# A change to a kernel

A Trainium2 kernel in raw Bass. Each change is traced through the code before it is run; then its result is given, and at the end why.

## The inputs

From the reference program:

~~~python
D_MODEL = 2048
BATCH = 1
SEQ = 256
DEPTH = 1
GRID_W = 64
CTX_LEN = 256
EPS = 1e-6
F32 = jnp.float32
SSD_D_INNER = 2048
SSD_HEADDIM = 64
SSD_HEADS = SSD_D_INNER // SSD_HEADDIM
SSD_GROUPS = 4
SSD_STATE = 128
SSD_CHUNK = 128
SSD_CONV = 5
SSD_GN = SSD_GROUPS * SSD_STATE
SSD_XBC = SSD_D_INNER + 2 * SSD_GN
HY_WIDTH = 2048
HY_ORDER = 2
HY_SHORT = 3
HY_EMB = 33
HY_BANDS = (HY_EMB - 1) // 2
HY_FILTER_HIDDEN = 64
HY_DECAY_TARGET = 1e-2
HY_FAST_DECAY_PCT = 0.3
HY_SLOW_DECAY_PCT = 1.5
N_BRANCH = 2
COL_Z = 0
COL_XBC = COL_Z + SSD_D_INNER
COL_DT = COL_XBC + SSD_XBC
COL_HY = COL_DT + 2 * SSD_HEADS
COL_GATE = COL_HY + (HY_ORDER + 1) * HY_WIDTH
IN_COLS = COL_GATE + N_BRANCH * D_MODEL
MOE_GROUPS = 4
MOE_PER_GROUP = 4
MOE_EXPERTS = MOE_GROUPS * MOE_PER_GROUP
MOE_HIDDEN = 512
MOE_TOPK = 2
kernel_name = 'hybrid_ssd_hyena_hmoe_dit_block'
~~~

The reference program's inputs, by name, type and shape:

~~~text
x: float32 [1, 256, 2048]
c: float32 [1, 2048]
ctx: float32 [1, 256, 2048]
c_ctx: float32 [2048]
ada_w: float32 [1, 2048, 12288]
ada_b: float32 [1, 12288]
norm1_g: float32 [1, 2048]
w_in: float32 [1, 2048, 15424]
ssd_conv_w: float32 [1, 5, 3072]
ssd_conv_b: float32 [1, 3072]
ssd_dt_bias: float32 [1, 2, 32]
ssd_a_log: float32 [1, 2, 32]
ssd_d: float32 [1, 32]
ssd_norm_g: float32 [1, 2048]
w_ssd_out: float32 [1, 2048, 2048]
hy_conv_w: float32 [1, 3, 6144]
hy_conv_b: float32 [1, 6144]
hy_f_w1: float32 [1, 33, 64]
hy_f_b1: float32 [1, 64]
hy_f_freq1: float32 [1, 64]
hy_f_w2: float32 [1, 64, 64]
hy_f_b2: float32 [1, 64]
hy_f_freq2: float32 [1, 64]
hy_f_w3: float32 [1, 64, 8192]
hy_bias: float32 [1, 2, 2048]
w_hy_out: float32 [1, 2048, 2048]
gate_b: float32 [1, 4096]
w_o: float32 [1, 2048, 2048]
norm2_g: float32 [1, 2048]
moe_w_rg: float32 [1, 2048, 4]
moe_b_rg: float32 [1, 4]
moe_w_re: float32 [1, 2048, 16]
moe_b_re: float32 [1, 16]
moe_w_gate: float32 [1, 16, 2048, 512]
moe_w_up: float32 [1, 16, 2048, 512]
moe_w_down: float32 [1, 16, 512, 2048]
final_g: float32 [2048]
~~~

## The kernel

This version passes the check below. Parts that the changes do not touch are left out, as marked.

~~~python
import math
from contextlib import ExitStack
import numpy as np
import concourse.bass as bass
from concourse import mybir
F32 = mybir.dt.float32
F32R = mybir.dt.float32r
ACT = mybir.ActivationFunctionType
ALU = mybir.AluOpType
AX_X = mybir.AxisListType.X
ds = bass.ds
P = 128
D = 2048
# ... lines 14 to 19 left out
HEADS, HDIM, GROUPS, STATE, CONV = 32, 64, 4, 128, 5
GH = HEADS // GROUPS
GC = GH * HDIM
# ... lines 23 to 31 left out
MG = EXPERTS // PER
SUB = 1024
RAW, HL = 8, 4
# ... lines 35 to 68 left out
    at = L / 2 - 0.5 - n
# ... lines 70 to 81 left out
class Steps:
    def __init__(self, sem):
        self.sem, self.base, self.i, self.per, self.local = sem, 0, None, 0, 0
# ... lines 85 to 88 left out
    def at(self, back=0):
# ... lines 90 to 93 left out
    def enter(self, i, per, start=0):
        self.base, self.local, self.i, self.per = self.base + self.local - start * per, 0, i, per
    def leave(self, end):
        assert self.local == self.per, (self.local, self.per)
        self.base, self.local, self.i = self.base + end * self.per, 0, None
# ... lines 99 to 102 left out
class Stream:
    def __init__(self, k, sem):
        self.k, self.done = k, 0
        self.full = [sem(f"raw_full{s}") for s in range(RAW)]
        self.w_used, self.hi_ready, self.lo_ready = sem("w_used"), sem("hi_ready"), sem("lo_ready")
        self.base = 0
    def slot(self, j, a):
        return self.k.raw[:, j % RAW, :].rearrange("p (a n) -> p a n", a=a)
    def hi(self, j, a):
        return self.k.w_hi[:, j % HL, :].rearrange("p (a n) -> p a n", a=a)
    def lo(self, j, a):
        return self.k.w_lo[:, j % HL, :].rearrange("p (a n) -> p a n", a=a)
    def load(self, sp, j, src):
        sp.dma_start(self.slot(j, src.shape[1]), src).then_inc(self.full[j % RAW], 16)
    def wait_full(self, eng, i, per, j):
        eng.wait_ge(self.full[j % RAW], i * (16 * per // RAW) + 16 * (self.done // RAW + j // RAW + 1))
    def feed(self, sp, iters, per, src, used, following, start=0):
        base = self.base if used is self.lo_ready else 0
        def one(i, last):
            for j in range(per):
                if last and j + RAW >= per and following is None:
                    continue
                sp.wait_ge(used, i * per + (j + 1 + base))
                if j + RAW < per:
                    self.load(sp, j, src(i, j + RAW))
                elif last:
                    self.load(sp, j, following(j + RAW - per))
                else:
                    self.load(sp, j, src(i + 1, j + RAW - per))
        if iters > 1:
            with sp.Fori(start, iters - 1) as i:
                one(i, False)
        one(iters - 1, True)
    def split_hi(self, act, i, per, j):
        self.wait_full(act, i, per, j)
        act.wait_ge(self.w_used, i * per + (j + 1 + self.base))
        act.activation(self.k.w_hi[:, j % HL, :], self.k.raw[:, j % RAW, :], ACT.Copy).then_inc(self.hi_ready, 1)
    def split_lo(self, dve, i, per, j):
        dve.wait_ge(self.hi_ready, i * per + (j + 1 + self.base))
        dve.tensor_tensor(self.k.w_lo[:, j % HL, :], self.k.raw[:, j % RAW, :],
                          self.k.w_hi[:, j % HL, :].bitcast(F32), ALU.subtract).then_inc(self.lo_ready, 1)
# ... lines 144 to 147 left out
def build(nc, io, consts):
    ctx = ExitStack()
    with ctx:
# ... lines 151 to 153 left out
        def place(name, shape, dt=F32, at=None):
            size = -(-4 * int(np.prod(shape[1:])) // 32) * 32
            where = addr[0] if at is None else at
            t = nc.alloc_sbuf_tensor_at(name, list(shape), dt, offset=where)
            assert where + size <= end, (name, where + size - end)
            if at is None:
                addr[0] += size
            k.where[name] = (where, where + size)
            return t
        def after(name):
            return k.where[name][1]
        def sem(name):
            return ctx.enter_context(nc.semaphore(name))
# ... lines 167 to 173 stand in the diff
        k.w_hi = place("w_hi", [P, HL, SUB], F32R)
        k.w_lo = place("w_lo", [P, HL, SUB], F32R)
        h_both = place("h", [P, 2, 2, KT, L], F32R)
        k.h_hi, k.h_lo = h_both[:, 0], h_both[:, 1]
        for part, name in enumerate(("h_hi", "h_lo")):
            start = k.where["h"][0] + part * 4 * 2 * KT * L
            k.where[name] = (start, start + 4 * 2 * KT * L)
        k.tri = place("tri", [P, 6, P])
        k.ident, k.upper, k.lower, k.below, k.above, k.ones = (k.tri[:, n, :] for n in range(6))
        k.vcol = place("vcol", [P, VEC_SLOTS * P])
        k.modc = place("modc", [P, 2, KT, 2])
        k.cpad = place("cpad", [P, KT, 32])
# ... lines 186 to 188 left out
        st = Stream(k, sem)
# ... lines 190 to 192 left out
        ada_w = wview(io["ada_w"][0])
        w_in = wview(io["w_in"][0])
        def ada_src(i, j):
            return ada_w[:, j // 2:j // 2 + 1, ds(i * D + (j % 2) * SUB, SUB)]
        def ada_strips(pe, bank, j, w):
            kt = j // 2
            for n in range(2):
                strip = 2 * (j % 2) + n
                mm = pe.matmul(bank[32 * strip:32 * strip + 32, :], k.cpad[:, kt, :], w[:, 0, n * 512:(n + 1) * 512],
                               start=(kt == 0), stop=(kt == KT - 1))
            return mm
        def col_src(w, c0, cols_per_iter, i, j):
            cb, q = j // 4, j % 4
            return w[:, 4 * q:4 * q + 4, ds(i * cols_per_iter + c0 + cb * 256, 256)]
        def row_src(w, c0, cols_per_iter, i, j):
            cb, q = j // 8, j % 8
            return w[:, 2 * q:2 * q + 2, ds(i * cols_per_iter + c0 + cb * 512, 512)]
        def xbc_src(i, j):
            return col_src(w_in, COL_XBC, 512, i, j)
        def z_src(i, j):
            return row_src(w_in, 0, GC, i, j)
# ... lines 214 to 222 left out
        full = place("p1_full", [P, 4, 512], at=k.where["p1_toks"][0])
        xt = place("p1_xt", [P, 2, KT, L], at=k.where["h_lo"][0])
        k.xb = place("xb", [P, 4, XB], at=free)
        k.ct = place("ct", [P, GROUPS, L], at=after("xb"))
        k.xbc_act = place("xbc_act", [P, 4, 512], at=after("ct"))
        wdt = place("wdt", [P, KT, 2 * HEADS], at=after("xbc_act"))
        wdt_s = place("p1_wdt_s", [P, KT, P], F32R, at=after("wdt"))
        assert after("p1_farg") <= k.where["wdt"][0]
# ... lines 231 to 239 stand in the diff
        FIRST1 = (0, 2, 6, 10, 14)
        LAST1 = len(TILES1) - 1
# ... lines 242 to 252 left out
        def first_src(n):
            kind, g, j = order1[n]
# ... lines 255 to 264 left out
        with nc.Block() as block:
            @block.sync
            def _(sp):
# ... lines 268 to 283 left out
                for n in range(RAW, len(order1) + RAW):
                    kind, g, j = order1[n - RAW]
# ... lines 286 to 306 left out
            def _(pe):
# ... lines 308 to 343 left out
                def project(kt):
                    m, kk = kt // 2, kt % 2
# ... lines 346 to 349 left out
                    for c in range(4):
                        cols = slice(c * P, (c + 1) * P)
# ... lines 352 to 359 left out
                def second_layer():
# ... lines 361 to 365 left out
                    mm.then_inc(s.h1mm, 1)
                mods(0, 0, 4)
                pe.wait_ge(s.norm, 4)
# ... lines 369 to 383 left out
                mm.then_inc(s.h1mm, 1)
# ... lines 385 to 387 left out
                for kt in range(12, 16):
                    tokens(kt)
# ... lines 390 to 397 stand in the diff
                project(1)
                columns(1)
# ... lines 400 to 402 left out
                for g in (2, 3):
                    first = FIRST1[g]
# ... lines 405 to 419 left out
            def _(act):
                own = Steps(s.act)
                def slab_high(m):
                    n = place1[PROJ, m, 0]
                    act.wait_ge(st.full[n % RAW], 16 * (n // RAW + 1))
                    act.wait_ge(st.w_used, m + 1)
                    act.activation(k.w_hi[:, m % HL, :], k.raw[:, n % RAW, :], ACT.Copy).then_inc(st.hi_ready, 1)
                def highs(g):
                    act.wait_ge(s.mod, 2 * g + 2)
                    for kt in range(FIRST1[g], FIRST1[g] + TILES1[g]):
# ... lines 430 to 432 left out
                        ins.then_inc(s.hi, 1)
                act.wait_ge(s.cols, 3)
                act.activation(k.cpad[:, :, 0:2].rearrange("p kt v -> p v kt"),
                               k.vcol[:, VEC_AT["c"]:VEC_AT["c"] + 2 * KT].rearrange("p (v kt) -> p v kt", v=2),
                               ACT.Silu).then_inc(s.cact, 1)
                act.wait_ge(s.in_tok, 16)
                for t in range(4):
                    if t == 2:
                        act.wait_ge(s.in_ctx, 16)
                    if t:
                        act.wait_ge(own.sem, own.at())
                    own.inc(act.activation(junk[:], toks[:, t, :], ACT.Square,
                                           accum_out=k.small[:, t:t + 1]))
# ... lines 446 to 452 stand in the diff
                                   ACT.Copy).then_inc(s.xt, 1)
                    if kt == 7:
                        slab_high(0)
                act.wait_ge(s.xt, KT)
                for g in range(LAST1 + 1):
                    highs(g)
                    if g in (0, 3):
                        act.wait_ge(s.h1arg, 2 if g else 1)
                        act.activation(k.hmid[:], farg[:, 0, :], ACT.Sin).then_inc(s.hm, 1)
# ... lines 462 to 467 left out
            def _(dve):
                own = k.own
                dve.memset(k.cpad[:], 0.0).then_inc(s.cols, 1)
                dve.wait_ge(s.in_c, 48)
                dve.tensor_reduce(strip_sum, k.ident.rearrange("p (n m) -> p m n", m=32)[:, 0:2, :], AX_X,
                                  ALU.add).then_inc(s.cols, 1)
                dve.wait_ge(s.colT, 1)
                dve.tensor_copy(k.vcol[:, 0:2 * KT], k.psum[4][:, 0:2 * KT]).then_inc(s.cols, 1)
                def slab_low(m):
                    n = place1[PROJ, m, 0]
                    dve.wait_ge(st.hi_ready, m + 1)
# ... lines 479 to 485 left out
                def sine_argument(bank, b, freq):
# ... lines 487 to 497 left out
                    dve.sem_inc(s.h1arg, 1)
                dve.wait_ge(s.act, 4)
                dve.tensor_scalar(k.small[:, 4:8], k.small[:, 0:4], 1.0 / D, EPS, ALU.mult,
                                  ALU.add).then_inc(s.norm, 1)
                dve.wait_ge(s.norm, 2)
# ... lines 503 to 505 left out
                    own.own(dve, ins)
                dve.sem_inc(s.norm, 2)
# ... lines 508 to 516 stand in the diff
                slab_low(0)
                bias = k.vcol[:, VEC_AT["ada_b"]:VEC_AT["ada_b"] + 2 * KT].rearrange("p (h kt) -> p h kt", h=2)
                gain = k.vcol[:, VEC_AT["norm1_g"]:VEC_AT["norm1_g"] + KT]
                def mod_columns(g):
                    dve.wait_ge(s.mT, g + 1)
                    if g == 0:
                        dve.wait_ge(s.cols, 4)
# ... lines 524 to 533 left out
                def modulated(kt):
                    if kt >= 4:
                        dve.wait_ge(s.lo, kt - 3)
                    for v in range(2):
                        dve.tensor_scalar(full[:, kt % 4, v * L:(v + 1) * L], xt[:, v, kt, :],
                                          k.modc[:, 1, kt, v:v + 1], k.modc[:, 0, kt, v:v + 1],
                                          ALU.mult, ALU.add).then_inc(s.fulls, 1)
                def lows(kt):
                    dve.wait_ge(s.fulls, 2 * kt + 2)
                    dve.wait_ge(s.hi, kt + 1)
                    dve.tensor_tensor(k.h_lo[:, :, kt, :], full[:, kt % 4, :].rearrange("p (v n) -> p v n", v=2),
                                      k.h_hi[:, :, kt, :].bitcast(F32), ALU.subtract).then_inc(s.lo, 1)
                dve.wait_ge(s.xt, KT)
                for g in range(LAST1 + 1):
                    if g == 2:
                        dve.wait_ge(s.h1mm, 2)
# ... lines 550 to 560 left out
                for j in range(AHEAD):
                    st.split_lo(dve, 1, 8, j)
        pad = place("p2_pad", [P, 2, XPAD + CPAD], at=after("wdt"))
        acc = place("p2_acc", [P, 2, CH_XC], at=after("p2_pad"))
        dtr = place("p3_dt", [P, 4, 64], at=after("wdt") + 6 * 4 * GC)
        adr = place("p3_ad", [P, 4, 64], at=after("p3_dt"))
        bc = place("p3_bc", [P, 5, HEADS], at=after("p3_ad"))
        assert after("p2_acc") <= k.where["p3_dt"][0]
        halves = place("p2_halves", [P, 64], at=after("p3_bc"))
# ... lines 570 to 581 stand in the diff
                sp.dma_start(bc[:, 0:2, :], io["ssd_dt_bias"].rearrange("a b h -> a (b h)")[0]
                             .partition_broadcast(P).rearrange("p (b h) -> p b h", b=2)).then_inc(s.bc, 16)
# ... lines 584 to 594 stand in the diff
                def step_tokens():
                    pe.wait_ge(s.zeroed, 2)
                    pe.wait_ge(s.dt_sb, 1)
# ... lines 598 to 600 left out
                    mm.then_inc(s.dt_tok, 1)
                def decay_sums():
                    pe.wait_ge(s.dts, 1)
# ... lines 604 to 625 left out
                def project(i, p, both, between):
                    pe.wait_ge(s.padded, i * 4 + 2 * p + 2)
                    n = 512 if both else L
                    for q in range(4):
                        j = 4 * p + q
                        pe.wait_ge(st.lo_ready, i * 8 + j + 1 + st.base)
# ... lines 632 to 638 left out
                        mm.then_inc(st.w_used, 1)
                        if q in between:
                            between[q]()
                def turn(i, p):
                    pe.wait_ge(s.silud, i * 4 + 2 * p + 4)
                    pe.wait_ge(s.tok_copied, i * 4 + 2 * p + 2)
# ... lines 645 to 649 left out
                def first_turn():
                    pe.wait_ge(s.dt_sb, 1)
                    turn(0, 0)
# ... lines 653 to 669 stand in the diff
                act.sem_inc(s.silud, 2)
                act.wait_ge(s.zeroed, 1)
                def copy_out(i, p, both):
                    act.wait_ge(st.w_used, i * 8 + 4 * p + 4 + HL + st.base)
                    act.wait_ge(s.conved, i * 4 + 2 * p + 2)
                    for c in range(2):
                        x = pad[:, c, 0:XPAD].rearrange("p (r n) -> p r n", r=ROWS)[:, :, 2:2 + GRID_W]
                        ins = act.activation(x, k.psum[2 * p + c][:, 0:L].rearrange("p (r n) -> p r n", r=ROWS),
                                             ACT.Copy)
# ... lines 679 to 693 left out
                def softplus():
                    act.wait_ge(s.bc, 48)
                    act.activation(bc[:, 2:4, :], bc[:, 2:4, :], ACT.Exp).then_inc(s.act, 1)
                    act.wait_ge(s.soft, 1)
# ... lines 698 to 700 left out
                    act.wait_ge(s.soft, 2)
                    act.activation(u4[:, 2, :], u4[:, 3, :], ACT.Ln).then_inc(s.act, 1)
                def decay_exps():
                    act.wait_ge(s.rest, 1)
# ... lines 705 to 723 stand in the diff
                silu(0, 0, True)
                copy_out(0, 1, True)
                st.split_hi(act, 1, 8, 4)
                softplus()
                st.split_hi(act, 1, 8, 5)
                silu(0, 1, True)
                st.split_hi(act, 1, 8, 6)
# ... lines 731 to 741 stand in the diff
                own = k.own
                dve.sem_inc(s.conved, 2)
                dve.sem_inc(s.tok_copied, 4)
                def conv(i, p, both):
# ... lines 746 to 754 left out
                    for tap in range(1, CONV):
                        for c in range(2):
                            dve.wait_ge(own.sem, own.at(1))
# ... lines 758 to 762 left out
                    dve.wait_ge(own.sem, own.at())
                    dve.sem_inc(s.conved, 2)
# ... lines 765 to 773 left out
                def softplus():
# ... lines 775 to 781 left out
                    dve.sem_inc(s.soft, 1)
                    dve.wait_ge(s.act, 3)
                    own.own(dve, dve.tensor_scalar(u4[:, 3, :], u4[:, 1, :], 1.0, None, ALU.add))
                    dve.sem_inc(s.soft, 1)
# ... lines 786 to 799 left out
                    dve.sem_inc(s.dts, 1)
                def decay_rest():
                    dve.wait_ge(s.sums, 1)
                    own.own(dve, dve.tensor_copy(u4[:, 0, 0:64], k.psum[7][:, 256:320]))
                    own.own(dve, dve.scalar_tensor_tensor(
                        out=ex[:, 4:6, :], in0=k.psum[6][:, 256:384].rearrange("p (t n) -> p t n", t=2), scalar=-1.0,
                        in1=u4[:, 0, 0:64].unsqueeze(1).to_broadcast([P, 2, 64]), op0=ALU.mult, op1=ALU.add))
# ... lines 807 to 819 stand in the diff
                conv(0, 0, True)
                st.split_lo(dve, 1, 8, 3)
                softplus()
                st.split_lo(dve, 1, 8, 4)
                conv(0, 1, True)
                tokens(0, 0)
                st.split_lo(dve, 1, 8, 5)
                decay_rest()
                st.split_lo(dve, 1, 8, 6)
# ... lines 829 to 841 stand in the diff
        h0 = place("p3_h0", [P, 2, GC], at=cl)
        hin = place("p3_hin", [P, 2, GC], at=after("p3_h0"))
# ... lines 844 to 846 left out
        hi0, lo0 = k.where["w_hi"][0], k.where["w_lo"][0]
# ... lines 848 to 854 left out
        spans = [spans0, spans1]
        assert after("p3_dec") <= hi0 + 4 * 4 * SUB and after("p3_spans0") <= cl + 4 * KT * L
        xw = place("p3_xw", [P, 6, GC], at=after("wdt"))
        arow = place("p3_arow", [P, 512], at=hi0 + 3 * 4 * SUB)
# ... lines 859 to 901 stand in the diff
                        mm = pe.matmul(k.psum[5][:, c * P:(c + 1) * P], bgt[:, c * P:(c + 1) * P],
                                       cgt[:, c * P:(c + 1) * P], start=True, stop=True)
                    mm.then_inc(s.cb, 1)
                    ada(2, 3)
                    pe.wait_ge(s.xw, g + 1)
                    for d in range(2):
                        for t in range(TT):
                            pe.matmul(k.psum[1 + d][:], bg[:, TT + t, :], xw[:, 2 * d + t, :],
# ... lines 910 to 912 left out
                    pe.matmul(k.psum[4][:], bg[:, 1, :], xw[:, 5, :], start=True, stop=True).then_inc(s.states, 1)
                    def between(z):
                        pe.wait_ge(s.spans, g * 4 + z + 1)
                        pe.wait_ge(s.spans_b, g * 4 + z + 1)
                        if z >= 2:
                            pe.wait_ge(s.dec, g * 4 + z - 1)
                        for h in range(4):
                            o = k.psum[6 + z % 2][:, h * P:(h + 1) * P]
                            pe.matmul(o, spans[z % 2][:, 0, h, :], k.upper, start=True, stop=False)
                            mm = pe.matmul(o, spans[z % 2][:, 1, h, :], k.lower, start=False, stop=True)
                        mm.then_inc(s.between, 1)
                    def within(z):
                        pe.wait_ge(s.mix, g * 4 + z + 1)
                        c, q = z // 2, z % 2
                        for h in range(4):
                            hh = (q * 4 + h) * HDIM
                            for d in range(2):
                                mm = pe.matmul(k.psum[5 - 4 * c][:, hh:hh + HDIM], mix[:, z % 2, d, h, :],
                                               xsg[:, c, hh:hh + HDIM], start=(d == 0), stop=(d == 1))
                        mm.then_inc(s.ydiag, 1)
                    def carried():
                        pe.wait_ge(s.hin, g + 1)
                        for bank, c, state in ((1, 0, h0[:, 0, :]), (2, 0, hin[:, 1, :]), (3, 1, hin[:, 0, :]),
                                               (4, 1, h0[:, 1, :])):
                            mm = pe.matmul(k.psum[bank][:], cgt[:, c * P:(c + 1) * P], state, start=True, stop=True)
                            if bank == 2:
                                ada(7, 8)
                        mm.then_inc(s.yoff, 1)
                    between(0)
                    ada(5, 6)
# ... lines 943 to 965 stand in the diff
                                   ACT.Copy).then_inc(s.staged, 1)
                    def spans_b(z):
                        if z >= 2:
                            act.wait_ge(s.between, g * 4 + z - 1)
                        for h in range(4):
                            col = 4 * (z % 2) + h + HEADS
                            ins = act.activation(spans[z % 2][:, 1, h, :], k.above, ACT.Copy,
                                                 scale=adr[:, z // 2, ds(g * GH + col, 1)])
                        ins.then_inc(s.spans_b, 1)
                    def decays(z):
                        act.wait_ge(s.between, g * 4 + z + 1)
                        if z >= 2:
                            act.wait_ge(s.mix, g * 4 + z - 1)
                        act.activation(dec[:, z % 2, :, :].rearrange("p h n -> p (h n)"), k.psum[6 + z % 2][:],
# ... lines 980 to 994 stand in the diff
                dve.sem_inc(s.ydone, 1)
                def heads(table, n, col, g):
                    return table[:, n, ds(g * GH + col, GH)].unsqueeze(2).to_broadcast([P, GH, HDIM])
                def by_head(a):
                    return a.rearrange("p (h n) -> p h n", h=GH)
                with dve.Fori(0, GROUPS) as g:
                    own.enter(g, 27)
                    dve.tensor_copy(bg[:], k.xb[:, :, ds(g * STATE + D, STATE)])
                    dve.tensor_copy(xsg[:], k.xb[:, 0:TT, ds(g * GC, GC)]).then_inc(s.staged, 1)
# ... lines 1004 to 1013 left out
                    ins.then_inc(s.xw, 1)
                    def spans_f(z):
                        if z >= 2:
                            dve.wait_ge(s.between, g * 4 + z - 1)
# ... lines 1018 to 1055 left out
                    dve.wait_ge(s.yoff, g + 1)
# ... lines 1057 to 1067 left out
                    for c in range(TT):
                        y = k.y[:, c, ds(g * GC, GC)]
                        dve.wait_ge(s.ydiag, g * 4 + 2 * c + 2)
                        own.inc(dve.tensor_tensor(y, y, k.psum[5 - 4 * c][:], ALU.add))
# ... lines 1072 to 1078 stand in the diff
        gz = place("p4_gz", [P, TT, GC], at=low)
        sq = place("p4_sq", [P, GC], at=after("p4_gz"))
        full4 = place("p4_full", [P, 4, L], at=after("p4_sq"))
# ... lines 1082 to 1084 left out
        (z.gate, z.yz, z.sq, z.ms, z.root, z.scaled, z.turned, z.full, z.hi, z.lo, z.sig, z.kept, z.kept0) = sems(
            "p4", "gate", "yz", "sq", "ms", "root", "scaled", "turned", "full", "hi", "lo", "sig", "kept", "kept0")
# ... lines 1087 to 1119 left out
        brow = place("p6_brow", [1, 512], at=k.where["tri"][0] + 4 * P)
# ... lines 1121 to 1141 left out
        with nc.Block() as block:
# ... lines 1143 to 1146 left out
            def _(pool):
                pool.wait_ge(z.lo, GROUPS)
                pool.memset(pad[:], 0.0).then_inc(s.zeroed, 1)
                def load_filter(n):
# ... lines 1151 to 1153 left out
                    cols = slice((n // 2) * 512, (n // 2) * 512 + 512)
# ... lines 1155 to 1195 left out
            def _(pe):
# ... lines 1197 to 1218 left out
                def quarter(n, q, banks, a):
                    pe.wait_ge(st.lo_ready, n + 1 + st.base)
                    for c in range(2):
                        for kk in range(4):
                            kt = 4 * q + kk
                            cols = slice(c * P, (c + 1) * P)
# ... lines 1225 to 1252 left out
                def project(b):
# ... lines 1254 to 1257 left out
                    for q in range(4):
                        j = HY0 + 4 * b + q
                        pe.wait_ge(st.lo_ready, j + 1 + st.base)
                        for c in range(2):
                            bank = k.psum[2 * (b % 2) + c]
                            for kk in range(4 if b < 24 else 0):
                                kt = 4 * q + kk
                                cols = slice(c * P, (c + 1) * P)
# ... lines 1266 to 1269 left out
                            for kk in range(0 if b < 24 else 4):
                                kt = 4 * q + kk
                                cols = slice(c * P, (c + 1) * P)
# ... lines 1273 to 1323 left out
                for i in range(5):
                    first, second = 2 * i - 2, 2 * i - 1
# ... lines 1326 to 1347 left out
            def _(act):
# ... lines 1349 to 1434 left out
                for i in range(5):
                    first, second = 2 * i - 2, 2 * i - 1
# ... lines 1437 to 1460 left out
            def _(dve):
# ... lines 1462 to 1465 left out
                def norm(i):
# ... lines 1467 to 1606 left out
                for i in range(5):
                    first, second = 2 * i - 2, 2 * i - 1
# ... lines 1609 to 1657 left out
        LIGHT = MG - 1
# ... lines 1659 to 1680 left out
        first = nc.alloc_sbuf_tensor_at("first", [P, MG], mybir.dt.int32, offset=after("halves8"))
# ... lines 1682 to 1691 left out
        most, rest, sel = k.small[:, 52:56], k.small[:, 56:60], k.small[:, 40:52].rearrange("p (q g) -> p q g", q=LIGHT)
# ... lines 1693 to 1744 left out
        def expert_src(n, base):
            kind, e, q = order[n - MOE0]
# ... lines 1747 to 1752 left out
        with nc.Block() as block:
# ... lines 1754 to 1794 left out
            def _(pe):
                for n in range(WO0):
# ... lines 1797 to 1802 left out
                    for c in range(2):
                        for kk in range(4):
# ... lines 1805 to 1807 left out
                            cols = slice(c * P, (c + 1) * P)
# ... lines 1809 to 2011 left out
            def _(act):
# ... lines 2013 to 2097 left out
                def light_highs(q):
                    if q:
                        act.wait_ge(s.spread, 8 * q)
                    for n in range(4):
                        cols = slice(n * 512, (n + 1) * 512)
# ... lines 2103 to 2152 left out
            def _(dve):
# ... lines 2154 to 2190 left out
                def residual(i):
                    dve.wait_ge(st.w_used, WO0 + 8 * i + 8 + HL + st.base)
                    cols = slice(i * 512, (i + 1) * 512)
# ... lines 2194 to 2376 left out
                def add_up(e, n):
# ... lines 2378 to 2380 left out
                    cols = slice(n * 512, (n + 1) * 512)
# ... lines 2382 to 2394 left out
                def read_light(q):
                    for n in range(4):
                        cols = slice(n * 512, (n + 1) * 512)
# ... lines 2398 to 2400 left out
                def add_spread(q, n):
                    for t in range(TT):
# ... lines 2403 to 2406 left out
                        cols = k.macc[:, t, n * 512:(n + 1) * 512]
# ... lines 2408 to 2491 left out
def kernel(**inputs):
# ... lines 2493 to 2495 left out
    arrays, io, consts = {}, {}, {}
    for name, value in inputs.items():
# ... lines 2498 to 2501 left out
        io[name] = nc.dram_tensor("in_" + name, a.shape, F32, kind="ExternalInput").ap()
    for name, a in shape_constants().items():
        arrays["table_" + name] = a
        consts[name] = nc.dram_tensor("table_" + name, a.shape, F32, kind="ExternalInput").ap()
    io["out"] = nc.dram_tensor("out", (1, L, D), F32, kind="ExternalOutput").ap()
# ... lines 2507 to 2509 left out
~~~

## The check

Each version is built for the chip and then run in the instruction-level simulator with its race detector on. The run must end, and the outputs must be finite and agree with the reference within bounds. A version can fail by a data race, a semaphore race, a deadlock, NaN or inf, wrong values, a read of memory that it has not written, or a refusal by the build. The simulator fills memory that was never written with NaN and refuses most reads of bytes that still belong to an earlier tile.

## Change 1, to the kernel above

~~~diff
--- before.py
+++ after.py
@@ -167,7 +167,6 @@
         def sems(phase, *names):
             return [sem(f"{phase}_{n}") for n in names]
         k.where = {}
-        k.pool_turn = sem("pool_turn")
         k.own = Steps(sem("dve_own"))
         k.psum = [ctx.enter_context(nc.psum_tensor(f"bank{b}", [P, 512], F32)) for b in range(8)]
         k.raw = place("raw", [P, RAW, SUB])
@@ -231,9 +230,9 @@
         strip_sum = k.small[:, 16:18]
         s = Box()
         (s.in_rows, s.in_c, s.in_tok, s.in_small, s.colT, s.cols, s.cact, s.raw_used, s.mrow, s.mT, s.mod, s.act, s.h1mm, s.h1arg, s.hm, s.tokT, s.xt, s.fulls, s.hi, s.lo, s.norm,
-         s.wdt, s.dt_hi, s.dt_lo, s.in_ctx) = sems(
+         s.wdt, s.in_ctx) = sems(
             "p1", "in_rows", "in_c", "in_tok", "in_small", "colT", "cols", "cact", "raw_used", "mrow", "mT", "mod", "act",
-            "h1mm", "h1arg", "hm", "tokT", "xt", "fulls", "hi", "lo", "norm", "wdt", "dt_hi", "dt_lo", "in_ctx")
+            "h1mm", "h1arg", "hm", "tokT", "xt", "fulls", "hi", "lo", "norm", "wdt", "in_ctx")
         AHEAD = 3
         k.steps_done = sem("p1_steps_done")
         TILES1 = (2, 4, 4, 4, 2)
@@ -390,8 +389,7 @@
                 columns(0)
                 mods(1, 2, 6)
                 pe.wait_ge(s.xt, KT)
-                pe.wait_ge(s.cols, 4)
-                pe.wait_ge(s.dt_lo, 1)
+                pe.wait_ge(s.cols, 5)
                 project(0)
                 mods(1, 6, 12)
                 mods(1, 12, 16)
@@ -446,7 +444,7 @@
                 act.wait_ge(s.norm, 1)
                 act.activation(k.small[:, 8:12], k.small[:, 4:8], ACT.Sqrt).then_inc(s.norm, 1)
                 act.wait_ge(s.wdt, 16)
-                act.activation(wdt_s[:, :, 0:64], wdt[:], ACT.Copy).then_inc(s.dt_hi, 1)
+                act.activation(wdt_s[:, :, 0:64], wdt[:], ACT.Copy).then_inc(s.cact, 1)
                 for kt in range(KT):
                     act.wait_ge(s.tokT, kt + 1)
                     act.activation(xt[:, :, kt, :], k.psum[kt % 4][:].rearrange("p (v n) -> p v n", v=2),
@@ -508,9 +506,9 @@
                 dve.wait_ge(s.colT, 1 + VEC_SLOTS)
                 dve.wait_ge(s.cact, 1)
                 dve.tensor_copy(k.vcol[:, 0:VEC_N], k.psum[5][:, 0:VEC_N]).then_inc(s.cols, 1)
-                dve.wait_ge(s.dt_hi, 1)
+                dve.wait_ge(s.cact, 2)
                 dve.tensor_tensor(wdt_s[:, :, 64:P], wdt[:], wdt_s[:, :, 0:64].bitcast(F32),
-                                  ALU.subtract).then_inc(s.dt_lo, 1)
+                                  ALU.subtract).then_inc(s.cols, 1)
                 dve.wait_ge(s.h1mm, 1)
                 sine_argument(k.psum[7][:, 256:512], 0, 1)
                 mod_rows(0)
@@ -570,12 +568,28 @@
         dtx = place("p2_dtx", [P, 512], at=k.where["wdt"][0])
         ex = place("p3_ex", [P, 8, 64], at=after("p2_dtx"))
         u4 = place("p2_u", [P, 4, 256], at=k.where["ct"][0])
+        gacc = place("p2_gacc", [P, 2, 512], at=k.where["ct"][0])
+        grow = place("p2_grow", [P, 512], at=k.where["p2_dtx"][0])
+        ada_rows = nc.dram_tensor("ada_rows", (1, 4 * D), F32, kind="Internal").ap()
+        k.ada_rows = ada_rows[0]
+        BESIDE = 2
+        order2 = [("x", 1, j) for j in range(8)]
+        for i in range(BESIDE, 6):
+            for j in range(8):
+                order2 += [("x", i, j), ("a", i - BESIDE, j)]
+        def beside_src(n):
+            kind, i, j = order2[n]
+            if kind == "x":
+                return xbc_src(i, j)
+            return ada_w[:, 2 * j:2 * j + 2, 2 * D + 512 * i:2 * D + 512 * (i + 1)]
+        def beside_full(eng, i, pos):
+            eng.wait_ge(st.full[pos % RAW], i * 32 + 16 * (st.done // RAW - 1 + pos // RAW))
         s = Box()
         (s.padded, s.conved, s.silud, s.turned, s.tok_copied, s.zeroed,
          s.bc, s.dt_sb, s.dt_tok, s.soft, s.act, s.dts, s.sums, s.rest,
-         s.exps) = sems(
+         s.exps, s.gbias, s.gadd, s.gsum, s.grow, k.ada_stored) = sems(
             "p2", "padded", "conved", "silud", "turned", "tok_copied", "zeroed", "bc",
-            "dt_sb", "dt_tok", "soft", "act", "dts", "sums", "rest", "exps")
+            "dt_sb", "dt_tok", "soft", "act", "dts", "sums", "rest", "exps", "gbias", "gadd", "gsum", "grow", "ada_stored")
         with nc.Block() as block:
             @block.sync
             def _(sp):
@@ -584,11 +598,36 @@
                 sp.dma_start(bc[:, 2:4, :], io["ssd_a_log"].rearrange("a b h -> a (b h)")[0]
                              .partition_broadcast(P).rearrange("p (b h) -> p b h", b=2)).then_inc(s.bc, 16)
                 sp.dma_start(bc[:, 4, :], io["ssd_d"][0].partition_broadcast(P)).then_inc(s.bc, 16)
-                st.feed(sp, 6, 8, xbc_src, st.lo_ready, lambda j: ada_src(2, j), start=1)
+                for n in range(RAW, len(order2) + RAW):
+                    kind, i, j = order2[n - RAW]
+                    if kind == "x":
+                        sp.wait_ge(st.lo_ready, st.base + 8 * i + j + 1)
+                    else:
+                        sp.wait_ge(s.gadd, 16 * i + 2 * j + 2)
+                    st.load(sp, n, beside_src(n) if n < len(order2) else ada_src(3, n - len(order2)))
             @block.gpsimd
             def _(pool):
                 pool.memset(pad[:], 0.0).then_inc(s.zeroed, 1)
                 pool.tensor_tensor(halves[:], k.ident[:, 0:64], k.ident[:, 64:P], ALU.add).then_inc(s.zeroed, 1)
+                pool.wait_ge(s.rest, 1)
+                def start_sum(m):
+                    if m >= 2:
+                        pool.wait_ge(s.gsum, m - 1)
+                    pool.memset(gacc[:, m % 2, :], 0.0).then_inc(s.zeroed, 1)
+                    pool.wait_ge(s.zeroed, m + 3)
+                    pool.dma_start(gacc[0:1, m % 2, :], io["ada_b"][0:1, 2 * D + 512 * m:2 * D + 512 * (m + 1)]
+                                   ).then_inc(s.gbias, 16)
+                def store_sum(m):
+                    pool.wait_ge(s.grow, m + 1)
+                    pool.dma_start(ada_rows[:, 512 * m:512 * (m + 1)], grow[0:1, :]).then_inc(k.ada_stored, 16)
+                start_sum(0)
+                start_sum(1)
+                start_sum(2)
+                store_sum(0)
+                start_sum(3)
+                for m in range(1, 4):
+                    store_sum(m)
+                pool.wait_ge(k.ada_stored, 64)
             @block.tensor
             def _(pe):
                 pe.sem_inc(s.turned, 4)
@@ -653,17 +692,28 @@
                 def second_turn():
                     pe.wait_ge(s.exps, 1)
                     turn(0, 1)
-                def body(i, first=False, last=False):
+                def beside_sum(i):
+                    pe.wait_ge(s.tok_copied, i * 4 + 6)
+                    pe.wait_ge(s.gadd, i * 16 - 16 * BESIDE + 16)
+                    pe.matmul(k.psum[4][0:32, :], k.ones[:, 0:32], gacc[:, (i - BESIDE) % 2, :], start=True,
+                              stop=True).then_inc(s.gsum, 1)
+                def body(i, first=False, last=False, beside=False):
                     project(i, 0, not last, {0: step_tokens, 2: first_turn, 3: decay_sums} if first else {})
                     if not first:
                         turn(i - 1, 1)
+                    if beside:
+                        beside_sum(i - 1)
                     project(i, 1, not last, {1: second_turn} if first else {})
                     if not last:
+                        if beside:
+                            pe.wait_ge(s.grow, i - BESIDE)
                         turn(i, 0)
                 body(1, first=True)
-                with pe.Fori(2, 5) as i:
-                    body(i)
-                body(5, last=True)
+                for i in range(2, 5):
+                    body(i, beside=i > BESIDE)
+                body(5, last=True, beside=True)
+                pe.wait_ge(s.grow, 3)
+                beside_sum(5)
             @block.scalar
             def _(act):
                 act.sem_inc(s.padded, 4)
@@ -705,19 +755,30 @@
                     for a, b in ((0, 4), (6, 8)):
                         act.activation(ex[:, a:b, :].rearrange("p n h -> p (n h)"), k.psum[6][:, a * 64:b * 64], ACT.Exp)
                     act.activation(ex[:, 4:6, :], ex[:, 4:6, :], ACT.Exp).then_inc(s.exps, 1)
-                def body(i, last=False):
-                    st.split_hi(act, i, 8, 0)
+                def split(i, j):
+                    beside_full(act, i, 2 * j)
+                    act.wait_ge(st.w_used, i * 8 + (j + 1 + st.base))
+                    act.activation(k.w_hi[:, j % HL, :], k.raw[:, 2 * j % RAW, :], ACT.Copy).then_inc(st.hi_ready, 1)
+                def row(i):
+                    act.wait_ge(s.gsum, i - BESIDE + 1)
+                    if i > BESIDE:
+                        act.wait_ge(k.ada_stored, 16 * (i - BESIDE))
+                    act.activation(grow[0:32, :], k.psum[4][0:32, :], ACT.Copy).then_inc(s.grow, 1)
+                def body(i, last=False, beside=False):
+                    split(i, 0)
                     silu(i - 1, 0, True)
                     for j in (1, 2):
-                        st.split_hi(act, i, 8, j)
+                        split(i, j)
                     copy_out(i - 1, 1, True)
                     for j in (3, 4):
-                        st.split_hi(act, i, 8, j)
+                        split(i, j)
                     silu(i - 1, 1, True)
                     for j in (5, 6):
-                        st.split_hi(act, i, 8, j)
+                        split(i, j)
                     copy_out(i, 0, not last)
-                    st.split_hi(act, i, 8, 7)
+                    if beside:
+                        row(i - 1)
+                    split(i, 7)
                 act.wait_ge(st.w_used, 8 + HL)
                 copy_out(0, 0, True)
                 st.split_hi(act, 1, 8, 3)
@@ -731,11 +792,12 @@
                 decay_exps()
                 st.split_hi(act, 1, 8, 7)
                 copy_out(1, 0, True)
-                with act.Fori(2, 5) as i:
-                    body(i)
-                body(5, last=True)
+                for i in range(2, 5):
+                    body(i, beside=i > BESIDE)
+                body(5, last=True, beside=True)
                 silu(5, 0, False)
                 copy_out(5, 1, False)
+                row(5)
                 silu(5, 1, False)
             @block.vector
             def _(dve):
@@ -807,13 +869,32 @@
                     dve.tensor_scalar(ex[:, 4:6, :], ex[:, 4:6, :], 0.0, None, ALU.min).then_inc(s.rest, 1)
                     dve.wait_ge(s.exps, 1)
                     own.own(dve, dve.tensor_tensor(ex[:, 2:6, :], ex[:, 2:6, :], dtr[:], ALU.mult))
+                def split(i, j):
+                    dve.wait_ge(st.hi_ready, i * 8 + (j + 1 + st.base))
+                    dve.tensor_tensor(k.w_lo[:, j % HL, :], k.raw[:, 2 * j % RAW, :],
+                                      k.w_hi[:, j % HL, :].bitcast(F32), ALU.subtract).then_inc(st.lo_ready, 1)
+                def beside(i, j):
+                    m = i - BESIDE
+                    pos = 2 * j + 1
+                    beside_full(dve, i, pos)
+                    if j == 0:
+                        dve.wait_ge(s.gbias, 16 * (m + 1))
+                    w = st.slot(pos, 2)
+                    for kk in range(2):
+                        kt = 2 * j + kk
+                        if kt:
+                            dve.wait_ge(s.gadd, 16 * m + kt)
+                        dve.scalar_tensor_tensor(out=gacc[:, m % 2, :], in0=w[:, kk, :], scalar=k.cpad[:, kt, 0:1],
+                                                 in1=gacc[:, m % 2, :], op0=ALU.mult, op1=ALU.add).then_inc(s.gadd, 1)
                 def body(i, last=False):
                     for j in range(4):
-                        st.split_lo(dve, i, 8, j)
+                        split(i, j)
+                        beside(i, j)
                     tokens(i - 1, 0)
                     conv(i - 1, 1, True)
                     for j in range(4, 8):
-                        st.split_lo(dve, i, 8, j)
+                        split(i, j)
+                        beside(i, j)
                     tokens(i - 1, 1)
                     conv(i, 0, not last)
                 step_copy()
@@ -829,13 +910,11 @@
                 st.split_lo(dve, 1, 8, 7)
                 tokens(0, 1)
                 conv(1, 0, True)
-                with dve.Fori(2, 5) as i:
-                    own.enter(i, 20, 2)
+                for i in range(2, 5):
                     body(i)
-                    own.leave(5)
                 body(5, last=True)
                 conv(5, 1, False)
-        st.done += 48
+        st.done += 16 + 64
         st.base += 48
         ch, cl = k.where["h_hi"][0] + 4 * KT * L, k.where["h_lo"][0] + 4 * KT * L
         k.y = place("y", [P, TT, D], at=ch)
@@ -859,43 +938,44 @@
         brow = place("p3_brow", [P, 512], at=after("p3_arow"))
         assert after("p3_brow") <= after("w_hi")
         s = Box()
-        (s.ada_used, s.ada_row, s.ada_dma, s.ada_sum, s.ada_free, s.staged, s.cb, s.xw, s.states, s.hin, s.yoff, s.spans, s.spans_b,
+        (s.ada_used, s.ada_row, s.ada_made, s.staged, s.cb, s.xw, s.states, s.hin, s.yoff, s.spans, s.spans_b,
          s.between, s.dec, s.mix, s.ydiag, s.ydone) = sems(
-            "p3", "ada_used", "ada_row", "ada_dma", "ada_sum", "ada_free", "staged", "cb", "xw", "states", "hin", "yoff", "spans",
+            "p3", "ada_used", "ada_row", "ada_made", "staged", "cb", "xw", "states", "hin", "yoff", "spans",
             "spans_b", "between", "dec", "mix", "ydiag", "ydone")
         ada_b = io["ada_b"][0:1, 2 * D:]
-        ada_rows = nc.dram_tensor("ada_rows", (1, 4 * D), F32, kind="Internal").ap()
-        k.ada_rows = ada_rows[0]
+        VECTORS, PER_PASS = 3, 24
         with nc.Block() as block:
             @block.sync
             def _(sp):
-                st.feed(sp, GROUPS, 32, lambda i, j: ada_src(i + 2, j), s.ada_used, lambda j: z_src(0, j))
+                for n in range(RAW, 32 * VECTORS + RAW):
+                    sp.wait_ge(s.ada_used, n - RAW + 1)
+                    st.load(sp, n, ada_src(3 + n // 32, n % 32) if n < 32 * VECTORS else z_src(0, n - 32 * VECTORS))
             @block.gpsimd
             def _(pool):
-                pool.memset(brow[:], 0.0).then_inc(s.ada_sum, 1)
-                pool.wait_ge(s.ada_sum, 1)
-                pool.sem_inc(s.ada_free, 1)
-                with pool.Fori(0, GROUPS) as g:
-                    pool.dma_start(brow[0:P:32, :], ada_b[:, ds(g * D, D)].rearrange("a (n c) -> (a n) c", n=4)
-                                   ).then_inc(s.ada_dma, 16)
-                    pool.wait_ge(s.ada_dma, g * 32 + 16)
+                pool.memset(brow[:], 0.0).then_inc(s.ada_made, 1)
+                pool.wait_ge(s.ada_made, 1)
+                pool.sem_inc(s.ada_made, 1)
+                for g in range(VECTORS):
+                    pool.dma_start(brow[0:P:32, :], ada_b[:, ds((g + 1) * D, D)].rearrange("a (n c) -> (a n) c", n=4)
+                                   ).then_inc(k.ada_stored, 16)
+                    pool.wait_ge(k.ada_stored, 64 + g * 32 + 16)
                     pool.wait_ge(s.ada_row, g + 2)
-                    pool.tensor_tensor(arow[:], arow[:], brow[:], ALU.add).then_inc(s.ada_sum, 1)
-                    pool.wait_ge(s.ada_sum, g + 2)
-                    pool.sem_inc(k.pool_turn, 1)
-                    pool.dma_start(ada_rows[:, ds(g * D, D)].rearrange("a (n c) -> (a n) c", n=4), arow[0:P:32, :]
-                                   ).then_inc(s.ada_dma, 16)
-                    pool.wait_ge(s.ada_dma, g * 32 + 32)
-                    pool.sem_inc(s.ada_free, 1)
+                    pool.tensor_tensor(arow[:], arow[:], brow[:], ALU.add).then_inc(s.ada_made, 1)
+                    pool.wait_ge(s.ada_made, 2 * g + 3)
+                    pool.dma_start(ada_rows[:, ds((g + 1) * D, D)].rearrange("a (n c) -> (a n) c", n=4), arow[0:P:32, :]
+                                   ).then_inc(k.ada_stored, 16)
+                    pool.wait_ge(k.ada_stored, 64 + g * 32 + 32)
+                    pool.sem_inc(s.ada_made, 1)
             @block.tensor
             def _(pe):
-                with pe.Fori(0, GROUPS) as g:
+                for g in range(GROUPS):
                     def ada(first, end):
-                        if first == 0:
-                            pe.wait_ge(s.ada_row, g + 1)
                         for j in range(2 * first, 2 * end):
-                            st.wait_full(pe, g, 32, j)
-                            ada_strips(pe, k.psum[0], j, st.slot(j, 1)).then_inc(s.ada_used, 1)
+                            n = PER_PASS * g + j
+                            if n % 32 == 0:
+                                pe.wait_ge(s.ada_row, n // 32 + 1)
+                            st.wait_full(pe, g, PER_PASS, j)
+                            ada_strips(pe, k.psum[0], n % 32, st.slot(j, 1)).then_inc(s.ada_used, 1)
                     ada(0, 2)
                     pe.wait_ge(s.staged, g * 2 + 2)
                     for c in range(TT):
@@ -943,23 +1023,24 @@
                     between(1)
                     ada(6, 7)
                     carried()
+                    within(0)
                     ada(8, 9)
-                    within(0)
+                    between(2)
+                    within(1)
                     ada(9, 10)
-                    between(2)
+                    between(3)
+                    within(2)
                     ada(10, 11)
-                    within(1)
+                    within(3)
                     ada(11, 12)
-                    between(3)
-                    ada(12, 13)
-                    within(2)
-                    ada(13, 15)
-                    within(3)
-                    ada(15, 16)
             @block.scalar
             def _(act):
                 act.sem_inc(s.ada_row, 1)
-                with act.Fori(0, GROUPS) as g:
+                def vector_row(v):
+                    act.wait_ge(s.ada_used, 32 * v + 32)
+                    act.wait_ge(s.ada_made, 2 * v + 2)
+                    act.activation(arow[:], k.psum[0][:], ACT.Copy).then_inc(s.ada_row, 1)
+                for g in range(GROUPS):
                     act.wait_ge(s.ydone, g + 1)
                     act.activation(bgt[:], k.xbc_act[:, ds(g, 1), 0:L].rearrange("p a n -> p (a n)"), ACT.Copy)
                     act.activation(cgt[:], k.ct[:, ds(g, 1), :].rearrange("p a n -> p (a n)"),
@@ -980,15 +1061,18 @@
                                        ACT.Exp).then_inc(s.dec, 1)
                     spans_b(0)
                     spans_b(1)
+                    if g == 1:
+                        vector_row(0)
                     decays(0)
                     spans_b(2)
                     decays(1)
+                    if g == 2:
+                        vector_row(1)
                     spans_b(3)
                     decays(2)
                     decays(3)
-                    act.wait_ge(s.ada_used, g * 32 + 32)
-                    act.wait_ge(s.ada_free, g + 1)
-                    act.activation(arow[:], k.psum[0][:], ACT.Copy).then_inc(s.ada_row, 1)
+                    if g == 3:
+                        vector_row(2)
             @block.vector
             def _(dve):
                 own = k.own
@@ -1072,7 +1156,7 @@
                     dve.wait_ge(own.sem, own.at())
                     dve.sem_inc(s.ydone, 1)
                     own.leave(GROUPS)
-        st.done += 128
+        st.done += 96
         k.ys_hi = place("ys_hi", [P, KT, L], F32R, at=free)
         k.ys_lo = place("ys_lo", [P, KT, L], F32R, at=after("ys_hi"))
         low = after("ys_lo")
~~~

### Trace

1. The hunks in diff order.
 - `pool_turn` goes.
 - Phase 1: `dt_hi` folds into `cact` (2) and `dt_lo` into `cols` (5).
 - Phase 2 places: `gacc` sits on `ct`/`u4` (4096 bytes) and `grow` on `dtx` (2048 bytes). There is a new order `order2`, and new semaphores `gbias`, `gadd`, `gsum`, `grow`, `ada_stored`.
 - SP: `feed` becomes an explicit loop. Pool: `start_sum`/`store_sum`.
 - PE: `beside_sum` writes bank 4, partitions 0:32. ACT: `split`, `row`. DVE: `split`, `beside`. The Fori loops are unrolled and `st.done` grows by 80.
 - Phase 3: three vectors instead of four, 24 strips per group, `ada_made`, `vector_row`, `st.done += 96`.

2. Phase 1 semaphores. ACT's Silu gives `cact` 1 and the `wdt_s` copy gives 2, both on ACT. DVE waits for 1 and then 2. `cols` goes 1, 2, 3 (the copy from bank 4), 4 (`vcol`), 5 (the `wdt_s` subtraction), all on DVE. PE's `wait_ge(s.cols, 5)` covers both old waits. Closed.

3. Does the SP order match the slots? The eight loads already in flight are x(1, 0..7), the first eight of `order2`. For i=2, j=0, n=8 and the slot is 0. `beside_full(act, 2, 0)` waits for 64 + 16(d-1) = 16(d+3), where d = `st.done // RAW`. Slot 0 has had d+2 earlier loads, then this one: d+3. For i=5, j=7, pos=15 the wait is 160 + 16(d-1+1) = 16(d+10). Slot 7 has had d+2 loads plus two per iteration for four iterations, so d+10. The total is 8+8+64 = 80 = `16 + 64`. Closed by the arithmetic.

4. Slot reuse. The x tile at (i, j) is replaced after `lo_ready` st.base+8i+j+1, which DVE raises after ACT has read. The a tile is replaced after `gadd` 16i+2j+2, the second of its two reads. PE reads only `w_hi`/`w_lo` here. Closed.

5. `s.zeroed` gains increments. PE waits for 2 in `step_tokens`. The third comes only after `pool.wait_ge(s.rest, 1)`, and `rest` follows `sums`, `dts` and `dt_tok`, all behind that wait. The waits for m+3 are 3, 4, 5, 6. Closed.

6. `gacc` against `u4`. The last printed read of `u4[:, 0, 0:64]` is in `decay_rest`, whose tail raises `rest` before the pool memset. `grow` is written over `dtx` only from `row(2)` in body(3), after the step work of body(1). No printed line contradicts that.

7. `gacc` against `ct` in iteration 5. Channels of i=5 are the C block. ACT's `silu(5, 0)` would write the first half after `row(4)` has waited for `gsum` 3, and `silu(5, 1)` the second half after `row(5)` waits for `gsum` 4. Those waits protect vectors 2 and 3.

8. `gbias`: can another increment meet a wait? `start_sum(0)` and `start_sum(1)` issue DMAs on one semaphore with no completion wait between them; only `zeroed` 4 separates them. DVE's first wait is `wait_ge(s.gbias, 16)`. The Trainium skill's DMA page says two DMAs in flight on one semaphore can fill each other's count, because engines finish independently. So the 16 can be a mixture. This is a real hazard; whether it is reported depends on how completions within one Pool queue are treated. `start_sum(2)` waits for `gsum` 1, which follows the first wait, so later ones are better ordered.

9. Operands: `scalar_tensor_tensor` reads raw, `cpad[:, kt, 0:1]` and `gacc`, all SBUF from partition 0. The matmul is 128 x 32 by 128 x 512 into one bank. The ones matrix sums partitions, and the bias stands only in partition 0, so each of 32 rows holds sum plus bias. Legal, and numerically sound.

10. Bank 4 and `tok_copied`. DVE starts with `sem_inc(s.tok_copied, 4)`. `turn(i, p)` waits for 4i+2p+2: turn(0,0) 2, turn(0,1) 4, turn(1,0) 6, turn(1,1) 8. So each `tokens` call accounts for 2. After `tokens(i, 0)` the value is 4i+6, which `beside_sum(i)` asks for.
 - body(3) calls beside_sum(2), wait 14; `tokens(2, 0)` in DVE's body(3) gives 14.
 - body(4) calls beside_sum(3), wait 18; reached.
 - body(5) calls beside_sum(4), wait 22; `tokens(4, 0)` gives 22.

11. The last call is `beside_sum(5)` after the loop. It waits for 5*4+6 = 26. Is there a `tokens(5, 0)`? DVE's body(5) runs `tokens(4, 0)`, `conv(4, 1, True)`, `tokens(4, 1)` and `conv(5, 0, False)`; then `conv(5, 1, False)` ends the engine's block. The calls are (0..4) x (0, 1), ten in all, so the total is 4 + 20 = 24. Iteration 5 holds C, which has no token copy, and PE skips `turn` when `last`.

12. Can anything else supply the missing 2? `conv` is printed to end in `sem_inc(s.conved, 2)`, and the silu count is carried by `silud`. The bodies of `tokens` and `silu` are left out, but the earlier waits fix 2 per tokens call. An unseen increment special to iteration 5 would have had no waiter before the change. PE therefore stands at 24 against 26.

13. Consequence: the fourth `gsum` is never raised. ACT's `row(5)` waits for `gsum` 4, so `silu(5, 1, False)` does not run. Pool's `store_sum(3)` waits for `grow` 4. The block cannot end.

14. Other `grow` waits: body(3) PE waits for `grow` 1 before `turn(3, 0)`; ACT's `row(2)` needs `gsum` 1, issued earlier on PE, and its preceding `copy_out(3, 0)` needs `project(3, 0)`, also earlier. No cycle. The wait for `grow` 3 before the final sum is met by `row(4)`.

15. Phase 3, briefly. The strips are 24*4 = 96 = 32*3. `vector_row(0)` in g=1 waits for `ada_used` 32; the eight strips needed from that group are issued by ada(0,2) and ada(2,3), six, then ada(5,6), two more, before `between(1)`. ACT needs only `spans_b(1)` before it, so PE reaches them. `ada_made` steps 2, 4, 6 match 2v+2. `vector_row(1)` needs strip 64 = 48+16, j=15, inside ada(7,8) in `carried`; that waits for `hin`, from `states`, independent of `decays(2)`. No cycle is visible there.

16. Weighing: the `gbias` sharing comes earlier in time but bites only if the two Pool DMAs are held to be unordered. The `tok_copied` shortfall of 2 holds on every schedule. The forecast is a hang at the end of phase 2, with the semaphore race as the main alternative.

Verdict before the run: it deadlocks (chance of passing: 6 in 100).

### Result

The version failed with a semaphore race.

~~~text
SemaphoreRace: DVE (I-2993) waits for semaphore $151 p2_gbias >= 16, which can be met by Pool (I-1407) (incremented it to 16) and also by Pool (I-1410) (incremented it to 32): on hardware the wait may pass after either.
~~~

## Trying a fix

Step 8 found this fault: I-1407 and I-1410 are the bias DMAs of `start_sum(0)` and `start_sum(1)`, and DVE's 16 is vector 0's wait. Pool must see each DMA's count before issuing the next. Step 11's missing count, 24 against 26, is mended too.

~~~diff
--- before.py
+++ after.py
@@ -618,4 +618,5 @@
                     pool.dma_start(gacc[0:1, m % 2, :], io["ada_b"][0:1, 2 * D + 512 * m:2 * D + 512 * (m + 1)]
                                    ).then_inc(s.gbias, 16)
+                    pool.wait_ge(s.gbias, 16 * (m + 1))
                 def store_sum(m):
                     pool.wait_ge(s.grow, m + 1)
@@ -694,5 +695,5 @@
                     turn(0, 1)
                 def beside_sum(i):
-                    pe.wait_ge(s.tok_copied, i * 4 + 6)
+                    pe.wait_ge(s.tok_copied, min(i, 4) * 4 + 6)
                     pe.wait_ge(s.gadd, i * 16 - 16 * BESIDE + 16)
                     pe.matmul(k.psum[4][0:32, :], k.ones[:, 0:32], gacc[:, (i - BESIDE) % 2, :], start=True,
~~~

The increment to 32 now follows the completed increment to 16, which makes DVE's wait safe; the Pool wait needs only its own DMA, so it adds no cycle. The last `beside_sum` asks for 22, reached by `tokens(4, 0)`, the last printed use of bank 4 before the sums. The bank choice in `turn` is left out, so that is likely rather than certain. A race elsewhere in the new semaphores remains the main risk. Chance of passing: 66 in 100.

The patched version passed the check.

The pass confirms that both hunks together suffice; neither was run alone, so the stall at 26 is not proven, and the patched version was not run on a chip. The patch cures the race. It gives up the overlap of each bias load with Pool's following work. "the last printed use of bank 4 before the sums" is false: no printed line ties `tokens` to bank 4, and `beside_sum(2)` and `beside_sum(3)` precede `tokens(4, 0)`. "Pool must see each DMA's count before issuing the next" is too strict: `start_sum(2)` and `start_sum(3)` wait for `gsum` 1 and 2, which PE raises after `project(3, 0)` and `project(4, 0)`, and these need `lo_ready` counts that DVE raises after its waits for `gbias` 32 and 48. For the race, only the wait behind the first load was needed.

## Why change 1 failed

The rule that decides: an increment which a wait did not count is safe when it is ordered after that wait, or after the increments that it counted. Here the second bias DMA was ordered after neither, since `zeroed` follows the memset and not the first load. The Trainium skill's DMA page adds that engines finish independently, so shares of both loads can make up the count.

Before the change, `pool.wait_ge(s.ada_dma, g * 32 + 16)` stood behind each bias load in phase 3 and gave that order.

A chip could be harmed: DVE could accumulate into partition 0 of `gacc` while bias bytes are still due, and lose either the bias or partial sums. That outcome was not run.

The trace in hindsight. Step 8 found the cause, but step 16 set it aside as biting "only if the two Pool DMAs are held to be unordered". The DMA page had already settled that: completion semaphores, not the queue, give the order. The wait also comes in iteration 2, well before `beside_sum(5)`, so the race is met first.



Step 15 miscounts. Strips j = 0 to 7 are needed from that group, and `ada(5, 6)` issues j = 10 and 11. Strips 6 and 7 likely come from a call in left-out lines ahead of it, and then no fault follows.

The shortfall of steps 11 to 13, 26 against 24, follows from the printed calls if each call of `tokens` adds 2; its body is left out, and the shortfall was not run by itself. In the patched version `min(i, 4) * 4 + 6` changes only i = 5, and asks there for 22.

To carry over. Where added code issues several DMAs that increment one semaphore, check for each wait on it that every increment which the wait does not count is ordered after that wait, or after the increments that it counts. When a race and a hang are found, rank the race first if the program reaches it before it stalls.
